# A change to a kernel

A Trainium2 kernel in raw Bass. Each change is traced through the code before it is run; then its result is given, and at the end why.

## The inputs

From the reference program:

~~~python
D_MODEL = 1024
BATCH = 1
SEQ = 512
DEPTH = 2
CHUNK = 64
Q_BLOCK = 128
D_FF = 2816
EPS = 1e-6
ROPE_BASE = 10000.0
ROPE_DIM = 32
MLA_HEADS = 8
MLA_Q_RANK = 256
MLA_KV_RANK = 128
MLA_NOPE = 64
MLA_ROPE = ROPE_DIM
MLA_V = 64
GLA_HEADS = 4
GLA_DK = 32
GLA_DV = 64
GLA_GATE_RANK = 16
GLA_TAU = 16.0
RET_HEADS = 4
RET_DK = ROPE_DIM
RET_DV = 64
MLA_WIDTH = MLA_HEADS * MLA_V
GLA_WIDTH = GLA_HEADS * GLA_DV
RET_WIDTH = RET_HEADS * RET_DV
MIX_WIDTH = MLA_WIDTH + GLA_WIDTH + RET_WIDTH
IN_SPLITS = (
    MLA_Q_RANK, MLA_KV_RANK, MLA_ROPE,
    GLA_HEADS * GLA_DK, GLA_HEADS * GLA_DK, GLA_WIDTH,
    GLA_GATE_RANK, GLA_WIDTH,
    RET_HEADS * RET_DK, RET_HEADS * RET_DK, RET_WIDTH,
    RET_WIDTH,
)
D_IN = sum(IN_SPLITS)
kernel_name = "hybrid_mla_gla_retention_macaron"
_drawn_inputs = setup_inputs
def setup_inputs(seed: int = 0) -> dict:
    key = jax.random.key(seed)
    ks = jax.random.split(key, 24)
    f32 = jnp.float32
    nrm = lambda k, shape, fan_in: jax.random.normal(k, shape, f32) * (fan_in ** -0.5)
    gain = lambda k, n: 1.0 + 0.02 * jax.random.normal(k, (DEPTH, n), f32)
    x = jax.random.normal(ks[0], (BATCH, SEQ, D_MODEL), f32)
    offset = jax.random.randint(ks[1], (BATCH, 1), 0, SEQ, dtype=jnp.int32)
    positions = offset + jnp.arange(SEQ, dtype=jnp.int32)[None, :]
    return {
        "x": x,
        "positions": positions,
        "ffn1_pre_g": gain(ks[2], D_MODEL),
        "ffn1_post_g": gain(ks[3], D_MODEL),
        "ffn1_w_gate": nrm(ks[4], (DEPTH, D_MODEL, D_FF), D_MODEL),
        "ffn1_w_up": nrm(ks[5], (DEPTH, D_MODEL, D_FF), D_MODEL),
        "ffn1_w_down": nrm(ks[6], (DEPTH, D_FF, D_MODEL), D_FF),
        "mix_pre_g": gain(ks[7], D_MODEL),
        "mix_post_g": gain(ks[8], D_MODEL),
        "w_in": nrm(ks[9], (DEPTH, D_MODEL, D_IN), D_MODEL),
        "mla_q_norm_g": gain(ks[10], MLA_Q_RANK),
        "mla_w_q_up": nrm(ks[11], (DEPTH, MLA_Q_RANK, MLA_HEADS * (MLA_NOPE + MLA_ROPE)), MLA_Q_RANK),
        "mla_kv_norm_g": gain(ks[12], MLA_KV_RANK),
        "mla_w_kv_up": nrm(ks[13], (DEPTH, MLA_KV_RANK, MLA_HEADS * (MLA_NOPE + MLA_V)), MLA_KV_RANK),
        "gla_w_gate_up": nrm(ks[14], (DEPTH, GLA_GATE_RANK, GLA_HEADS * GLA_DK), GLA_GATE_RANK),
        "gla_b_gate": 0.1 * jax.random.normal(ks[15], (DEPTH, GLA_HEADS * GLA_DK), f32),
        "gla_norm_g": gain(ks[16], GLA_DV),
        "ret_norm_g": gain(ks[17], RET_DV),
        "w_out": nrm(ks[18], (DEPTH, MIX_WIDTH, D_MODEL), MIX_WIDTH),
        "ffn2_pre_g": gain(ks[19], D_MODEL),
        "ffn2_post_g": gain(ks[20], D_MODEL),
        "ffn2_w_gate": nrm(ks[21], (DEPTH, D_MODEL, D_FF), D_MODEL),
        "ffn2_w_up": nrm(ks[22], (DEPTH, D_MODEL, D_FF), D_MODEL),
        "ffn2_w_down": nrm(ks[23], (DEPTH, D_FF, D_MODEL), D_FF),
    }
def setup_inputs(seed=0):
    import zlib
    import numpy as np
    out = dict(_drawn_inputs(seed))
    spreads = {}
    factors = {'mla_q_norm_g': 8.0,
     'mla_kv_norm_g': 7.035,
     'gla_norm_g': 14.664,
     'ret_norm_g': 15.744,
     'ffn2_pre_g': 3.818,
     'ffn2_post_g': 5.538}
    for name, (base, spread) in spreads.items():
        noise = np.random.default_rng([zlib.crc32(name.encode()), seed]).standard_normal(out[name].shape)
        drawn = base * np.exp(spread * noise) if base else spread * noise
        out[name] = __import__('jax').numpy.asarray(drawn.astype(out[name].dtype))
    for name, factor in factors.items():
        out[name] = (out[name] * factor).astype(out[name].dtype)
    return out
~~~

## The kernel

This version passes the check below. Parts that the changes do not touch are left out, as marked.

~~~python
from contextlib import ExitStack
import concourse.bass as bass
from concourse import mybir
ALU = mybir.AluOpType
ACT = mybir.ActivationFunctionType
F32 = mybir.dt.float32
F32R = mybir.dt.float32r
I32 = mybir.dt.int32
AX_X = mybir.AxisListType.X
P = 128
SEQ = 512
D = 1024
DT = D // P
DEPTH = 2
FF = 2816
FT = FF // P
CHUNK = 64
NCHUNK = SEQ // CHUNK
BLK = SEQ // P
EPS = 1e-6
TAU = 16.0
HEADS = 8
NOPE, ROPE, DV = 64, 32, 64
# ... lines 24 to 26 left out
GV = GH * DV
# ... lines 28 to 30 left out
IN_PAIRS, OUT_PAIRS = 8, 4
MIX_PAIRS = IN_PAIRS + OUT_PAIRS
PAIRS = 2 * FFN_PAIRS + MIX_PAIRS
SLAB = 8 * P
STAGES = 3 * DEPTH
SHARES = (0.5, 1.0, 0.5)
# ... lines 37 to 56 left out
BLOCK = KH * P
# ... lines 58 to 65 left out
QK_BANK, LIN_BANKS, OUT_BANK = 0, (1, 6), 7
RING = (2, 3, 4, 5)
STEPS = HEADS * BLK
AHEAD = 3
EXP_AHEAD = 2
# ... lines 71 to 77 stand in the diff
    if i == 1:
        return 3 if stage % 3 == 2 else 1
# ... lines 80 to 95 left out
def hybrid_trunk(nc, x_in, positions, stream, gains_in, norm_gains, w_q_up, w_kv_up, w_gate_up, b_gate, consts, out):
    ctx = ExitStack()
    with ctx:
        def sb(name, shape, dt=F32, stack=ctx):
            return stack.enter_context(nc.sbuf_tensor(name, shape, dt))
        per_layer, ahead = {}, {}
        def sem(name, times, before=0):
            made = ctx.enter_context(nc.semaphore(name))
            per_layer[made], ahead[made] = times, before
            return made
        def counter(layer):
            def due(semaphore, n):
                return layer * per_layer[semaphore] + n + ahead[semaphore]
            return due
        ps = ctx.enter_context(nc.psum_tensor("ps", [P, 8, 512], F32))
# ... lines 111 to 132 left out
        ident = sb("ident", [P, P])
# ... lines 134 to 143 left out
        rstd = sb("rstd", [P, 32])
# ... lines 145 to 150 left out
        total = sb("total", [P, 2, 2 * BLK])
        share = sb("share", [P, 2, BLK])
# ... lines 153 to 173 left out
        with ExitStack() as summing:
# ... lines 175 to 180 stand in the diff
        heads = sb("heads", [P, 4, SEQ])
        gq, gk, rq, rk = (heads[:, t, :] for t in range(4))
        v_tok = sb("v_tok", [P, BLK, 2 * GV])
        gates = [gate, up, f_first, gate3]
        cos = sb("cos", [P, SEQ])
        sin = sb("sin", [P, SEQ])
# ... lines 187 to 192 stand in the diff
        const = sb("const", [P, CONSTS])
        sb("const_end", [P, 8])
        zg = sb("zg", [P, SEQ])
        eb = sb("eb", [P, SEQ])
        enb = sb("enb", [P, SEQ])
        kf = sb("kf", [P, SEQ])
        kb = sb("kb", [P, SEQ])
# ... lines 200 to 204 left out
        qT = sb("qT", [P, 2, SEQ])
# ... lines 206 to 211 stand in the diff
        decay = const[:, C_DEC:C_DEC + GH * P].rearrange("p (h i) -> p h i", h=GH)
# ... lines 213 to 218 left out
        head_sel = const[:, C_HSEL:C_HSEL + 2]
# ... lines 220 to 225 stand in the diff
        def wH(slot):
# ... lines 227 to 238 left out
        pair_done = sem("pair_done", 0)
# ... lines 240 to 259 left out
        mean_ready = sem("mean_ready", 1)
# ... lines 261 to 266 stand in the diff
        t3_made = sem("t3_made", 0)
# ... lines 268 to 294 left out
        out_stored = sem("out_stored", 0)
# ... lines 296 to 302 stand in the diff
        sine_ready = sem("sine_ready", 2)
# ... lines 304 to 308 left out
        latent_ready = sem("latent_ready", 3)
        wqH_ready = sem("wqH_ready", 1)
# ... lines 311 to 316 stand in the diff
        cum_ready = sem("cum_ready", 1)
# ... lines 318 to 335 left out
        o_kept = sem("o_kept", BLK)
# ... lines 337 to 344 left out
        vm_psum = sem("vm_psum", BLK)
# ... lines 346 to 349 left out
        k_psum = sem("k_psum", HEADS // 2)
# ... lines 351 to 359 left out
        share_ready = sem("share_ready", HEADS // 2)
        share_spread = sem("share_spread", HEADS // 2)
# ... lines 362 to 365 left out
        def _(sp):
            def load_pair(p):
                sp.dma_start(raw[:, p % 2, :], stream[p]).then_inc(landed[p % 2], 16)
            def load_norm_gains(k):
                for j, row in enumerate((2 * k, 2 * k + 1)):
                    if 1 < row < 2 * STAGES + 1:
                        sp.dma_start(norm_g[:, j, :], norm_gains[row].partition_broadcast(P)).then_inc(norm_g_landed, 16)
            sp.dma_start(x[:, 0, :], x_in[:, 0, :]).then_inc(x_landed[0], 16)
            sp.dma_start(norm_g[0:1, 1, :], norm_gains[1:2]).then_inc(row_landed, 16)
            sp.dma_start(ident[:], consts[:, C_ID:C_ID + P]).then_inc(ident_landed, 16)
            sp.dma_start(x[:, 1, :], x_in[:, 1, :]).then_inc(x_landed[1], 16)
            load_pair(0)
            for b in range(2, BLK):
                sp.dma_start(x[:, b, :], x_in[:, b, :]).then_inc(x_landed[b], 16)
            load_pair(1)
            sp.dma_start(gains_all[:], gains_in.rearrange("l p g -> p l g")).then_inc(gains_landed, 16)
            for stage in range(STAGES):
                base, pairs = first_pair_of(stage), MIX_PAIRS if stage % 3 == 1 else FFN_PAIRS
                for p in range(base, base + pairs):
                    if p < 2:
                        continue
                    sp.wait_ge(wH_ready, p - 1)
                    sp.wait_ge(wL_ready, p - 1)
                    if p == base + FT + 6:
                        sp.wait_ge(pair_done, base + FT + 2)
                        load_norm_gains(stage + 1)
                    load_pair(p)
# ... lines 393 to 398 stand in the diff
                sp.dma_start(out[:, b, :], x[:, b, :]).then_inc(out_stored, 16)
            sp.wait_ge(out_stored, 16 * BLK)
        @block.tensor
        def _(pe):
            mm = nc.tensor.matmul
# ... lines 404 to 409 left out
            def three(dst, wh, wl, xh, xl, start, stop):
                mm(dst, wh, xh, start=start, stop=False)
                mm(dst, wh, xl, start=False, stop=False)
                return mm(dst, wl, xh, start=False, stop=stop)
# ... lines 414 to 422 left out
            def half_pair(slot, banks, half, widths, middle):
                tok = slice(half * SEQ // 2, (half + 1) * SEQ // 2)
                for k in range(DT):
                    if k in middle:
                        turn_block(*middle[k])
                    for j in range(2):
                        at = j * SLAB + k * P
# ... lines 430 to 433 left out
            def first_half(base):
                tok = slice(0, SEQ // 2)
                def part(w, xs, start, stop):
                    for k in range(DT):
                        for j in range(2):
                            at = j * SLAB + k * P
# ... lines 440 to 464 left out
            for layer in range(DEPTH):
                due = counter(layer)
                def tiles_pair(p, slot, banks, middle=None):
                    wait_pair(p)
                    for k in range(DT):
                        if k == DT // 2 and middle is not None:
                            middle()
                        for j in range(2):
                            at = j * SLAB + k * P
# ... lines 474 to 476 left out
                def down_tile(slot, d, held, first, last_pair):
                    b, half = divmod(d, 2)
                    tok = slice(b * P, (b + 1) * P)
                    for j in range(2):
                        cols = slice(j * SLAB + half * SEQ, j * SLAB + (half + 1) * SEQ)
# ... lines 482 to 549 left out
                def mixer(stage, base):
                    def pair(i, banks, **kw):
                        tiles_pair(base + i, i % 2, banks, **kw)
                    def values_pair(i, banks):
                        s = i % 2
                        wait_pair(base + i)
                        for b in range(BLK):
                            dst = ps[:, banks[b // 2], (b % 2) * GV:(b % 2 + 1) * GV]
                            for k in range(DT):
                                at, tok = k * GV, slice(b * P, (b + 1) * P)
# ... lines 560 to 576 left out
                    pe.wait_ge(in_kept, due(in_kept, 8))
                    mm(ps[:, 6, :], ones_row[:], sq[:, 0, :], start=True, stop=False)
                    mm(ps[:, 6, :], ones_row[:], sq[:, 1, :], start=False, stop=True)
                    mm(ps[:, 0, :], ones_row[:], acc[:], start=True, stop=True).then_inc(latent_summed, 1)
                    pe.wait_ge(in_kept, due(in_kept, 6))
                    values_pair(5, (4, 5))
                    pe.wait_ge(log_ready, due(log_ready, 1))
                    for b in range(BLK):
                        last = mm(ps[:, 7, b * P:(b + 1) * P], zg[:, b * P:(b + 1) * P], tri, start=True, stop=True)
# ... lines 586 to 589 left out
                    mm(ps[:, 5, :], rot, rq[:], start=True, stop=True).then_inc(rot_ready, 1)
                    def rotate_rk():
# ... lines 592 to 598 stand in the diff
                    for b in range(BLK):
                        last = nc.tensor.transpose(ps[:, 6, b * P:(b + 1) * P], zg[:, b * P:(b + 1) * P], ident[:])
                    last.then_inc(kt_psum, 1)
                    pe.wait_ge(ret_ready, due(ret_ready, 1))
                    for b in range(BLK):
# ... lines 604 to 612 stand in the diff
                        elif h >= 4:
                            pe.wait_ge(share_kept, due(share_kept, h // 2 - 1))
# ... lines 615 to 617 left out
                        if h == 0:
                            pe.wait_ge(wqL_ready, due(wqL_ready, 1))
                            pe.wait_ge(mqL_ready, due(mqL_ready, 1))
                        for k in range(2):
                            at = (k * HEADS + h) * P
                            last = three(ps[:, QK_BANK, :], WH[:, 0, at:at + P], WL[:, 0, at:at + P],
                                         mq_parts[:, k, :], mq_parts[:, 2 + k, :], k == 0, k == 1)
                        last.then_inc(q_psum, 1)
# ... lines 626 to 633 stand in the diff
                        for c in range(2 if b < BLK - 1 else 1):
                            rows = slice(c * CHUNK, (c + 1) * CHUNK)
                            mm(ps[:, LIN_BANKS[c], 0:GV], kt_gla[rows, b, :], v_tok[rows, b, 0:GV], start=True, stop=True)
                            last = mm(ps[:, LIN_BANKS[c], GV:2 * GV], kt_ret[rows, b, :], v_tok[rows, b, GV:2 * GV],
# ... lines 638 to 657 left out
                    def linear_values(b):
                        pe.wait_ge(gr_ready, due(gr_ready, b + 1))
                        pe.wait_ge(low_kept, due(low_kept, b + 1))
                        for kind, (attn, state) in enumerate(((attn_g, s_gla), (attn_r, s_ret))):
                            for h in range(GH):
                                rows = slice(DV * (h % 2), DV * (h % 2 + 1))
                                at = (2 * kind + h // 2) * P
# ... lines 665 to 667 left out
                                for c in range(2):
# ... lines 669 to 671 left out
                                    last = mm(ps[rows, LIN_BANKS[1], at + c * CHUNK:at + (c + 1) * CHUNK],
                                              state[:, n - 1, h * DV:(h + 1) * DV],
# ... lines 674 to 676 left out
                    def linear_squares(t):
                        pe.wait_ge(o_sq, due(o_sq, t + 1))
                        for c in range(BLK):
                            last = mm(ps[:, LIN_BANKS[0], t * 8 + 2 * c:t * 8 + 2 * c + 2], sq[:, t % 2, c * P:(c + 1) * P],
# ... lines 681 to 695 stand in the diff
                            state_parts(n + 2)
                        elif n < NORM_STEP:
                            b, part = divmod(n - LIN_STEP, PARTS)
                            if part == 0:
                                linear_scores(b)
                            elif part == PARTS - 1:
                                linear_values(b)
                        elif NORM_STEP < n <= NORM_STEP + 2:
                            for t in range(2):
                                linear_squares(2 * (n - NORM_STEP - 1) + t)
                        elif GATE_STEP <= n < GATE_STEP + 4:
                            linear_spread(n - GATE_STEP)
# ... lines 708 to 727 left out
                    def values(p):
# ... lines 729 to 732 left out
                        for kk in range(b + 1):
                            for e in range(2):
                                last = mm(ps[e * DV:(e + 1) * DV, OUT_BANK, b * P:(b + 1) * P],
                                          v_mla[:, kk, (h + e) * DV:(h + e + 1) * DV],
                                          p_of[(2 * p + e) % 3][:, kk * P:(kk + 1) * P], start=kk == 0, stop=kk == b)
                        last.then_inc(valued, 1)
                    def spread_shares(i):
                        pe.wait_ge(share_ready, due(share_ready, i + 1))
                        if i < HEADS // 2 - 1:
# ... lines 742 to 759 stand in the diff
                    mm(ps[:, LIN_BANKS[0], :], twice[NOPE:QK, :], krgg[NOPE:QK, :], start=True,
# ... lines 761 to 770 left out
                    for n in range(STEPS):
# ... lines 772 to 775 left out
                        if n < LIN_STEP:
                            linear(n)
                        if i < HEADS // 2:
                            if n % 8 == 0:
                                make_q(2 * i)
                            elif n % 8 == 2:
# ... lines 782 to 791 stand in the diff
                            if n + AHEAD == STEPS:
                                pe.wait_ge(o_normed, due(o_normed, 4))
                                pe.wait_ge(headsL_ready, due(headsL_ready, 2))
                                wait_pair(base + IN_PAIRS)
                            down_tile(0, MIX_START[n + AHEAD - STEPS], mixed(0), True, False)
                    values(STEPS // 2 - 1)
                    for d in MIX_REST:
                        if d == QK_BANK:
                            pe.wait_ge(share_kept, due(share_kept, HEADS // 2))
                        if d == OUT_BANK:
                            pe.wait_ge(heads_scaled, due(heads_scaled, HEADS // 2))
                        last = down_tile(0, d, mixed(0), True, False)
                    last.then_inc(pair_done, 1)
                    pe.wait_ge(headsL_ready, due(headsL_ready, HEADS // 2))
# ... lines 806 to 811 left out
        def _(act):
            af = nc.scalar.activation
            steps = [0]
            for layer in range(DEPTH):
                due = counter(layer)
                def link(instruction):
                    steps[0] += 1
                    instruction.then_inc(act_step, 1)
                    act.wait_ge(act_step, due(act_step, steps[0]))
                def high(p, m, raw_slot, slot, done):
# ... lines 822 to 826 left out
                def high_half(base, i, j):
                    act.wait_ge(landed[(base + i) % 2], 16 * ((base + i) // 2 + 1))
                    act.wait_ge(pair_done, base + i - 1)
                    half = slice(j * SLAB, (j + 1) * SLAB)
# ... lines 831 to 962 left out
                def mixer(stage, base):
# ... lines 964 to 1002 left out
                    af(eb[:], ps[:, 7, :], ACT.Exp).then_inc(exp_ready, 1)
                    af(enb[:], ps[:, 7, :], ACT.Exp, scale=-1.0).then_inc(exp_ready, 1)
                    for n in range(NCHUNK):
                        tok = slice(n * CHUNK, (n + 1) * CHUNK)
# ... lines 1007 to 1012 left out
                    act.wait_ge(pair_done, base + 7)
                    act.wait_ge(mix_landed, due(mix_landed, 16 * 7))
                    af(WH[:, 0, :], wq[:].rearrange("p k c -> p (k c)"), ACT.Copy).then_inc(wqH_ready, 1)
                    for t in range(4):
                        if t == 2:
# ... lines 1018 to 1025 stand in the diff
                    act.wait_ge(kt_psum, due(kt_psum, 2))
                    af(kt_ret[:].rearrange("p b f -> p (b f)"), ps[:, 7, :], ACT.Copy).then_inc(kt_kept, 1)
                    def keep_q(h):
# ... lines 1029 to 1032 left out
                        af(q_of[h % 4][r, :], ps[r, QK_BANK, :], ACT.Copy).then_inc(q_kept, 1)
                    def keep_k(i):
                        act.wait_ge(k_psum, due(k_psum, i + 1))
                        if i >= 2:
                            act.wait_ge(scored, due(scored, (i - 1) * 8))
                        for h in (2 * i, 2 * i + 1):
                            r = nope_rows(h)
                            af(k_of[h % 4][r, :], ps[r, QK_BANK, :], ACT.Copy).then_inc(k_kept, 1)
                    def exps(m):
                        width = (head_and_block(m)[1] + 1) * P
                        act.wait_ge(top_ready, due(top_ready, m + 1))
                        if m >= 16 and m % 8 == 0:
                            act.wait_ge(share_ready, due(share_ready, m // 8 - 1))
# ... lines 1046 to 1066 left out
                    def linear(n):
                        if LIN_STEP <= n < NORM_STEP:
                            b, part = divmod(n - LIN_STEP, PARTS)
                            if part == 0:
                                act.wait_ge(gated_scored, due(gated_scored, b + 1))
                                if b >= 1:
                                    act.wait_ge(gr_used, due(gr_used, b))
                                up_scores = ps[:, LIN_BANKS[1], 0:GV].rearrange("p (h i) -> p h i", h=GH)
                                for c in range(2):
                                    r = slice(c * CHUNK, (c + 1) * CHUNK)
                                    last = af(attn_g[r, :, r], up_scores[r], ACT.Copy)
                                last.then_inc(up_kept, 1)
                            elif part == PARTS - 1:
                                act.wait_ge(gr_used, due(gr_used, b + 1))
                                af(heads[:, :, b * P:(b + 1) * P],
                                   ps[:, LIN_BANKS[1], :].rearrange("p (t i) -> p t i", t=4), ACT.Copy).then_inc(o_kept, 1)
                        elif NORM_STEP <= n < NORM_STEP + 2:
                            if n == NORM_STEP:
                                act.wait_ge(o_kept, due(o_kept, BLK))
                            for t in range(2 * (n - NORM_STEP), 2 * (n - NORM_STEP) + 2):
                                if t >= 2:
                                    act.wait_ge(o_sq_used, due(o_sq_used, t - 1))
                                af(sq[:, t % 2, :], heads[:, t, :], ACT.Square).then_inc(o_sq, 1)
                        elif GATE_STEP + 2 <= n < GATE_STEP + 6:
                            t = n - GATE_STEP - 2
                            act.wait_ge(o_gated, due(o_gated, t + 1))
                            af(xH[:, 4 + t, :], heads[:, t, :], ACT.Copy).then_inc(gatedH_ready, 1)
# ... lines 1094 to 1143 left out
        def _(dve):
# ... lines 1145 to 1150 left out
            for layer in range(DEPTH):
                due = counter(layer)
                def link(instruction):
                    steps[0] += 1
                    instruction.then_inc(dve_step, 1)
                    dve.wait_ge(dve_step, due(dve_step, steps[0]))
# ... lines 1157 to 1161 left out
                def low_half(base, i, j):
                    if j == 0:
                        dve.wait_ge(wH_ready, base + i + 1)
                    half = slice(j * SLAB, (j + 1) * SLAB)
                    last = tt(WL[:, i % 2, half], raw[:, (base + i) % 2, half], WH[:, i % 2, half].bitcast(F32),
                              ALU.subtract)
                    if j:
                        last.then_inc(wL_ready, 1)
# ... lines 1170 to 1333 left out
                def mixer(stage, base):
# ... lines 1335 to 1338 left out
                    def keep(bank, dst, r0=0, r1=P):
                        nc.vector.tensor_copy(dst[r0:r1], ps[r0:r1, bank, :]).then_inc(in_kept, 1)
# ... lines 1341 to 1367 left out
                    stt(zg[:], ps[:, 7, :], 0.0, kf[:], ALU.min, ALU.subtract).then_inc(log_ready, 1)
# ... lines 1369 to 1373 left out
                    for j in range(2):
                        stt(mq[:, j, :], mq[:, j, :], gains_all[:, layer, G_Q + j:G_Q + j + 1], sq[:, 0, :], ALU.mult,
                            ALU.mult).then_inc(latent_ready, 1)
                    stt(ckv[:], ckv[:], gains_all[:, layer, G_KV:G_KV + 1], acc[:], ALU.mult, ALU.mult).then_inc(latent_ready, 1)
                    dve.wait_ge(exp_ready, due(exp_ready, 3))
                    tt(kf[:], gk[:], enb[:], ALU.mult).then_inc(k_ready, 1)
                    tt(kb[:], gk[:], eb[:], ALU.mult).then_inc(k_ready, 1)
                    tt(zg[:], zg[:], gk[:], ALU.mult).then_inc(k_ready, 1)
                    def turn(i, t, bank, r0, r1):
                        dve.wait_ge(rot_ready, due(rot_ready, i + 1))
                        tmp = prob[r0:r1, 0, :]
# ... lines 1385 to 1393 stand in the diff
                    dve.wait_ge(mqH_ready, due(mqH_ready, 1))
                    tt(mq_parts[:, 2:4, :], mq[:], mq_parts[:, 0:2, :].bitcast(F32), ALU.subtract).then_inc(mqL_ready, 1)
                    dve.wait_ge(rope_ready, due(rope_ready, 1))
                    link(turn(0, rq, 5, 0, P))
                    link(turn(1, rk, 7, 0, P))
# ... lines 1399 to 1407 stand in the diff
                    dve.wait_ge(kpe_ready, due(kpe_ready, 1))
                    def turn_q(h):
# ... lines 1410 to 1413 left out
                        tt(q_of[h % 4][r, :], ps[r, QK_BANK, :], cos[r, :], ALU.mult).then_inc(q_ready, 1)
                    def add_states(b):
                        dve.wait_ge(ds_ready, due(ds_ready, b + 1))
                        for c in range(2 if b < BLK - 1 else 1):
# ... lines 1418 to 1422 left out
                            else:
                                at = n * CHUNK + CHUNK - 1
# ... lines 1425 to 1444 left out
                    def decayed(b):
# ... lines 1446 to 1448 left out
                        scores = ps[:, LIN_BANKS[0], GV:2 * GV].rearrange("p (h i) -> p h i", h=GH)
                        for c in range(2):
# ... lines 1451 to 1456 stand in the diff
                        if t < 3:
# ... lines 1458 to 1461 left out
                        stt(heads[:, t, :], heads[:, t, :], gains_all[:, layer, g:g + 1], ps[:, LIN_BANKS[t % 2], :], ALU.mult,
                            ALU.mult).then_inc(o_normed, 1)
                    def linear(n):
                        if n < LIN_STEP:
                            add_states(n + 2)
                        elif n < NORM_STEP:
                            b, part = divmod(n - LIN_STEP, PARTS)
                            if part == 0:
                                decayed(b)
                            elif part == 1:
                                keep_low(b)
                        elif n == NORM_STEP + 2:
                            dve.wait_ge(col_ready, due(col_ready, 1))
# ... lines 1475 to 1484 stand in the diff
                        s = ps[:, RING[m % 4], :]
                        link(nc.vector.memset(s[0:CHUNK, width - CHUNK:width], MASKED))
                        link(nc.vector.reduce_max(top[:, m % 4:m % 4 + 1], s[:, 0:width], AX_X))
                        ts(minus_top[:, m % 4:m % 4 + 1], top[:, m % 4:m % 4 + 1], -(QK ** -0.5), None,
                           ALU.mult).then_inc(top_ready, 1)
                    def invert_totals(i):
# ... lines 1491 to 1498 stand in the diff
                        if i:
                            dve.wait_ge(headsL_ready, due(headsL_ready, i))
                        tt(head_out, ps[:, OUT_BANK, :], head_share, ALU.mult).then_inc(heads_scaled, 1)
# ... lines 1502 to 1534 left out
        def _(pool):
# ... lines 1536 to 1551 left out
            for layer in range(DEPTH):
# ... lines 1553 to 1599 left out
                pool.wait_ge(pair_done, base + IN_PAIRS)
# ... lines 1601 to 1603 left out
                def queries(b):
                    if b >= 2:
                        pool.wait_ge(gr_used, due(gr_used, b - 1))
                    tok = slice(b * P, (b + 1) * P)
                    for kind, (q, decays) in enumerate(((gq, eb), (gq, enb), (rq, None))):
                        for h in range(GH):
                            r = slice(h * DK, (h + 1) * DK)
                            if decays is not None:
                                last = nc.gpsimd.tensor_tensor(qx[r, kind, b % 2, h, :], q[r, tok], decays[r, tok], ALU.mult)
                            else:
                                last = nc.gpsimd.tensor_tensor(
                                    qx[r, kind, b % 2, h, :].rearrange("p (c i) -> p c i", c=2),
                                    q[r, tok].rearrange("p (c i) -> p c i", c=2),
# ... lines 1617 to 1622 stand in the diff
                    queries(b)
                def low_heads(i):
                    pool.wait_ge(headsH_ready, due(headsH_ready, i + 1))
                    nc.gpsimd.tensor_tensor(xL[:, i, :], head_out, xH[:, i, :].bitcast(F32),
                                            ALU.subtract).then_inc(headsL_ready, 1)
# ... lines 1628 to 1631 left out
                def low_gated(t):
                    pool.wait_ge(gatedH_ready, due(gatedH_ready, t + 1))
                    nc.gpsimd.tensor_tensor(xL[:, 4 + t, :], heads[:, t, :], xH[:, 4 + t, :].bitcast(F32),
                                            ALU.subtract).then_inc(gatedL_ready, 1)
                pool.wait_ge(gate_silu, due(gate_silu, 4))
                for t in range(4):
                    pool.wait_ge(o_normed, due(o_normed, t + 1))
                    nc.gpsimd.tensor_tensor(heads[:, t, :], heads[:, t, :], gates[t][:], ALU.mult).then_inc(o_gated, 1)
# ... lines 1640 to 1647 left out
def pack(np, inputs):
# ... lines 1649 to 1653 left out
    for l in range(DEPTH):
# ... lines 1655 to 1665 left out
        at = np.cumsum([0, 256, 128, 32, 128, 128, 256, 16, 256, 128, 128, 256, 256])
# ... lines 1667 to 1677 left out
    cols = [inputs[n].reshape(DEPTH, -1, P) for n in ("mla_q_norm_g", "mla_kv_norm_g")]
# ... lines 1679 to 1703 left out
    same = p // CHUNK == i // CHUNK
    c[:, C_ID:C_ID + P] = np.eye(P)
    c[:, C_TRI:C_TRI + P] = (same & (p <= i)) / TAU
    half = ROPE // 2
# ... lines 1708 to 1737 left out
~~~

## The check

Each version is built for the chip and then run in the instruction-level simulator with its race detector on. The run must end, and the outputs must be finite and agree with the reference within bounds. A version can fail by a data race, a semaphore race, a deadlock, NaN or inf, wrong values, a read of memory that it has not written, or a refusal by the build. The simulator fills memory that was never written with NaN and refuses most reads of bytes that still belong to an earlier tile.

## Change 1, to the kernel above

~~~diff
--- before.py
+++ after.py
@@ -71,7 +71,7 @@
 LIN_STEP = 2
 PARTS = 3
 NORM_STEP = LIN_STEP + PARTS * BLK
-GATE_STEP = NORM_STEP + 6
+GATE_STEP = NORM_STEP + 7
 def slot_of(stage, i):
     if i == 0:
         return 2
@@ -175,6 +175,10 @@
             sb("t_head", [P, 2, SEQ], F32, summing)
             T = sb("T", [P, 4, KH, HALF], F32, summing)
         x_late = squares[:].rearrange("p a (k i) -> p (a k) i", i=HALF)
+        with ExitStack() as keys:
+            wkH = sb("wkH", [P, SEQ], F32R, keys)
+            ckvH = sb("ckvH", [P, SEQ], F32R, keys)
+            ckvL = sb("ckvL", [P, SEQ], F32R, keys)
         mq = sb("mq", [P, 2, SEQ])
         ckv = sb("ckv", [P, SEQ])
         krgg = sb("krgg", [P, SEQ])
@@ -187,6 +191,8 @@
         with ExitStack() as queries:
             mq_parts = sb("mq_parts", [P, 4, SEQ], F32R, queries)
         wq = sb("wq", [P, 2, HEADS * P])
+        with ExitStack() as low_part:
+            wkvL = sb("wkvL", [P, HEADS * (NOPE + DV)], F32R, low_part)
         wkv = sb("wkv", [P, HEADS * (NOPE + DV)])
         wgu = sb("wgu", [P, GH * DK])
         bias = sb("bias", [P, GH * DK])
@@ -206,6 +212,8 @@
         kT = sb("kT", [P, 2, SEQ])
         v_mla = sb("v_mla", [P, BLK, HEADS * DV])
         prob = sb("prob", [P, 3, SEQ])
+        with ExitStack() as values_part:
+            wvH = sb("wvH", [P, HEADS * DV], F32R, values_part)
         probT = sb("probT", [P, 2, SEQ])
         tri = const[:, C_TRI:C_TRI + P]
         rot = const[:, C_ROT:C_ROT + P]
@@ -220,6 +228,8 @@
         inv_freq = const[:, C_INV:C_INV + 1]
         q_of = (qT[:, 0, :], qT[:, 1, :], acc[:], q_spare[:])
         k_of = (kT[:, 0, :], kT[:, 1, :], sin[:], zg[:])
+        share_wide = krgg[:]
+        roots_wide = (eb[:], enb[:], kf[:], kb[:])
         head_share, head_out = (t[:].rearrange("p b f -> p (b f)") for t in (kt_gla, kt_ret))
         p_of = (probT[:, 0, :], probT[:, 1, :], ks_ret[:])
         further = {3: W3, 4: W4, 5: W5}
@@ -261,6 +271,7 @@
         rstd_ready = sem("rstd_ready", 1)
         spread_ready = sem("spread_ready", 1)
         o_spread = sem("o_spread", 3)
+        widened = sem("widened", 4)
         silu_ready = sem("silu_ready", 0)
         h_ready = sem("h_ready", 0)
         x_late_ready = sem("x_late_ready", 0)
@@ -296,7 +307,7 @@
         pool_passed = sem("pool_passed", 0)
         dve_passed = sem("dve_passed", 0)
         mix_landed = sem("mix_landed", 16 * 7)
-        in_kept = sem("in_kept", 12)
+        in_kept = sem("in_kept", 8)
         v_kept = sem("v_kept", 2)
         gate_silu = sem("gate_silu", 4)
         angle_ready = sem("angle_ready", 1)
@@ -311,6 +322,10 @@
         wqL_ready = sem("wqL_ready", 1)
         mqH_ready = sem("mqH_ready", 1)
         mqL_ready = sem("mqL_ready", 1)
+        wkvH_ready = sem("wkvH_ready", 2)
+        wkvL_ready = sem("wkvL_ready", 2)
+        ckvH_ready = sem("ckvH_ready", 1)
+        ckvL_ready = sem("ckvL_ready", 1)
         z_ready = sem("z_ready", 1)
         soft_ready = sem("soft_ready", 1)
         log_ready = sem("log_ready", 1)
@@ -393,6 +408,7 @@
                 if stage % 3 == 1:
                     sp.wait_ge(q_psum, HEADS * (stage // 3 + 1))
                     sp.wait_ge(k_psum, HEADS // 2 * (stage // 3 + 1))
+                    sp.wait_ge(share_spread, HEADS // 2 * (stage // 3 + 1))
                     load_norm_gains(stage + 1)
             for b in range(BLK):
                 sp.wait_ge(x_ready, BLK * (STAGES - 1) + b + 1)
@@ -592,7 +608,7 @@
                         pe.wait_ge(exp_ready, due(exp_ready, 3))
                         mm(ps[:, 7, :], rot, rk[:], start=True, stop=True).then_inc(rot_ready, 1)
                     pair(7, (2, 3), middle=rotate_rk)
-                    pe.wait_ge(in_kept, due(in_kept, 10))
+                    pe.wait_ge(gate_silu, due(gate_silu, 2))
                     mm(ps[0:QK, 1, :], rot[NOPE:QK, 0:QK], krgg[NOPE:QK, :], start=True, stop=True).then_inc(rot_ready, 1)
                     pe.wait_ge(k_ready, due(k_ready, 3))
                     pe.wait_ge(latent_ready, due(latent_ready, 3))
@@ -604,9 +620,9 @@
                         last = nc.tensor.transpose(ps[:, 7, b * P:(b + 1) * P], ks_ret[:, b * P:(b + 1) * P], ident[:])
                     last.then_inc(kt_psum, 1)
                     def make_values(b):
-                        mm(ps[:, RING[b], :], ckv[:, b * P:(b + 1) * P],
-                           wkv[:, HEADS * NOPE:],
-                           start=True, stop=True).then_inc(vm_psum, 1)
+                        tok = slice(b * P, (b + 1) * P)
+                        three(ps[:, RING[b], :], ckvH[:, tok], ckvL[:, tok], wvH[:], wkvL[:, HEADS * NOPE:],
+                              True, True).then_inc(vm_psum, 1)
                     def make_q(h):
                         if h % 2:
                             pe.wait_ge(k_kept, due(k_kept, h + 1))
@@ -626,8 +642,11 @@
                     def make_k(i):
                         pe.wait_ge(q_kept, due(q_kept, 2 * i + 1))
                         pe.wait_ge(q_ready, due(q_ready, 2 * i + 1))
-                        mm(ps[:, QK_BANK, :], wkv[:, 2 * i * NOPE:(2 * i + 2) * NOPE],
-                           ckv[:], start=True, stop=True).then_inc(k_psum, 1)
+                        if i == 0:
+                            pe.wait_ge(wkvL_ready, due(wkvL_ready, 2))
+                        cols = slice(2 * i * NOPE, (2 * i + 2) * NOPE)
+                        three(ps[:, QK_BANK, :], wkH[:, cols], wkvL[:, cols], ckvH[:], ckvL[:],
+                              True, True).then_inc(k_psum, 1)
                     def state_parts(b):
                         if b:
                             pe.wait_ge(state_ready, due(state_ready, b))
@@ -681,15 +700,12 @@
                                       head_sel, start=True, stop=True)
                         last.then_inc(o_sq_used if t < 3 else col_ready, 1)
                     def linear_spread(t):
-                        if t == 0:
-                            pe.wait_ge(rstd_ready, due(rstd_ready, 1))
+                        pe.wait_ge(widened, due(widened, t + 1))
                         if t >= 2:
                             pe.wait_ge(o_normed, due(o_normed, t - 1))
                         for c in range(BLK):
-                            for h in range(2):
-                                at = t * 8 + 2 * c + h
-                                last = mm(ps[h * DV:(h + 1) * DV, LIN_BANKS[t % 2], c * P:(c + 1) * P],
-                                          rstd[:, at:at + 1].broadcast_to([P, DV]), ident[:], start=True, stop=True)
+                            tok = slice(c * P, (c + 1) * P)
+                            last = nc.tensor.transpose(ps[:, LIN_BANKS[t % 2], tok], roots_wide[t][:, tok], ident[:])
                         last.then_inc(o_spread if t < 3 else spread_ready, 1)
                     def linear(n):
                         if n < LIN_STEP:
@@ -742,18 +758,17 @@
                             pe.wait_ge(q_kept, due(q_kept, 2 * i + 4))
                             pe.wait_ge(q_ready, due(q_ready, 2 * i + 4))
                         for b in range(BLK):
-                            for e in range(2):
-                                at = 2 * b + e
-                                last = mm(ps[e * DV:(e + 1) * DV, QK_BANK, b * P:(b + 1) * P],
-                                          share[:].rearrange("p a b -> p (a b)")[:, at:at + 1].broadcast_to([P, DV]),
-                                          ident[:], start=True, stop=True)
+                            tok = slice(b * P, (b + 1) * P)
+                            last = nc.tensor.transpose(ps[:, QK_BANK, tok], share_wide[:, tok], ident[:])
                         last.then_inc(share_spread, 1)
                     def mixed(i):
                         return [(xH[:, 2 * i + a, :], xL[:, 2 * i + a, :]) for a in range(2)]
+                    pe.wait_ge(wkvL_ready, due(wkvL_ready, 1))
+                    pe.wait_ge(ckvL_ready, due(ckvL_ready, 1))
                     make_values(2)
                     make_values(3)
                     make_q(0)
-                    pe.wait_ge(in_kept, due(in_kept, 12))
+                    pe.wait_ge(gate_silu, due(gate_silu, 4))
                     make_values(0)
                     make_values(1)
                     pe.wait_ge(kpe_ready, due(kpe_ready, 1))
@@ -782,10 +797,10 @@
                                 make_k(i)
                             elif n % 8 == 4:
                                 make_q(2 * i + 1)
+                        if n >= LIN_STEP:
+                            linear(n)
                         if n % 8 == 7:
                             spread_shares(i - 1)
-                        if n >= LIN_STEP:
-                            linear(n)
                         if n + AHEAD < STEPS:
                             scores(n + AHEAD)
                         else:
@@ -1018,8 +1033,14 @@
                             act.wait_ge(latent_ready, due(latent_ready, 2))
                             act.wait_ge(wqL_ready, due(wqL_ready, 1))
                             af(mq_parts[:, 0:2, :], mq[:], ACT.Copy).then_inc(mqH_ready, 1)
-                        act.wait_ge(in_kept, due(in_kept, 9 + t))
-                        af(gates[t][:], gates[t][:], ACT.Silu).then_inc(gate_silu, 1)
+                            af(wvH[:], wkv[:, HEADS * NOPE:], ACT.Copy).then_inc(wkvH_ready, 1)
+                            act.wait_ge(mqL_ready, due(mqL_ready, 1))
+                            act.wait_ge(latent_ready, due(latent_ready, 3))
+                            af(ckvH[:], ckv[:], ACT.Copy).then_inc(ckvH_ready, 1)
+                            af(wkH[:], wkv[:, 0:HEADS * NOPE], ACT.Copy).then_inc(wkvH_ready, 1)
+                        if t % 2 == 0:
+                            act.wait_ge(pair_done, base + 7 + t // 2)
+                        af(gates[t][:], ps[:, t, :], ACT.Silu).then_inc(gate_silu, 1)
                     af(table_column[:], minus_half[:, 0:1], ACT.Exp)
                     act.wait_ge(kt_psum, due(kt_psum, 1))
                     af(kt_gla[:].rearrange("p b f -> p (b f)"), ps[:, 6, :], ACT.Copy).then_inc(kt_kept, 1)
@@ -1385,9 +1406,6 @@
                         link(tt(t[r0:r1, :], t[r0:r1, :], cos[r0:r1, :], ALU.mult))
                         link(tt(tmp, ps[r0:r1, bank, :], sin[r0:r1, :], ALU.mult))
                         return tt(t[r0:r1, :], t[r0:r1, :], tmp, ALU.add)
-                    dve.wait_ge(pair_done, base + 7)
-                    keep(0, gates[0])
-                    keep(1, gates[1])
                     dve.wait_ge(wqH_ready, due(wqH_ready, 1))
                     tt(WL[:, 0, :], wq[:].rearrange("p k c -> p (k c)"), WH[:, 0, :].bitcast(F32),
                        ALU.subtract).then_inc(wqL_ready, 1)
@@ -1399,9 +1417,8 @@
                     tt(ks_ret[:].rearrange("p (n i) -> p n i", n=NCHUNK), rk.rearrange("p (n i) -> p n i", n=NCHUNK),
                        k_dec.rearrange("p (o i) -> p o i", o=1).broadcast_to([P, NCHUNK, CHUNK]),
                        ALU.mult).then_inc(ret_ready, 1)
-                    dve.wait_ge(pair_done, base + 8)
-                    keep(2, gates[2])
-                    keep(3, gates[3])
+                    dve.wait_ge(ckvH_ready, due(ckvH_ready, 1))
+                    tt(ckvL[:], ckv[:], ckvH[:].bitcast(F32), ALU.subtract).then_inc(ckvL_ready, 1)
                     link(turn(2, krgg, 1, NOPE, QK))
                     ts(cos[ROPE:NOPE, :], sin[ROPE:NOPE, :], sign[ROPE:NOPE, :], None, ALU.mult)
                     ts(cos[QK:P, :], sin[QK:P, :], sign[QK:P, :], None, ALU.mult).then_inc(kpe_ready, 1)
@@ -1451,6 +1468,13 @@
                             r = slice(c * CHUNK, (c + 1) * CHUNK)
                             last = tt(attn_r[r, :, r], scores[r], decay[r, :, r], ALU.mult)
                         last.then_inc(gr_ready, 1)
+                    def widen(t):
+                        if t == 0:
+                            dve.wait_ge(o_kept, due(o_kept, BLK))
+                            dve.wait_ge(rstd_ready, due(rstd_ready, 1))
+                        nc.vector.tensor_copy(roots_wide[t].rearrange("p (a i) -> p a i", i=DV),
+                                              rstd[:, t * 8:t * 8 + 8].rearrange("p (a o) -> p a o", o=1).broadcast_to(
+                                                  [P, 2 * BLK, DV])).then_inc(widened, 1)
                     def normed_output(t):
                         if t == 0:
                             dve.wait_ge(o_kept, due(o_kept, BLK))
@@ -1475,10 +1499,12 @@
                             ts(mean[:], ps[:, LIN_BANKS[0], 0:32], 1.0 / DV, EPS, ALU.mult, ALU.add).then_inc(mean_ready, 1)
                         if n in (23, 24):
                             low_half(base, IN_PAIRS, n - 23)
+                        if GATE_STEP - 1 <= n < GATE_STEP + 3:
+                            widen(n - GATE_STEP + 1)
                         if GATE_STEP <= n < GATE_STEP + 4:
                             normed_output(n - GATE_STEP)
-                        if n in (GATE_STEP + 9, GATE_STEP + 10):
-                            low_half(base, IN_PAIRS + 1, n - GATE_STEP - 9)
+                        if n in (28, 29):
+                            low_half(base, IN_PAIRS + 1, n - 28)
                     def tops(m):
                         width = (head_and_block(m)[1] + 1) * P
                         dve.wait_ge(scored, due(scored, m + 1))
@@ -1491,8 +1517,10 @@
                         dve.wait_ge(exped, due(exped, 8 * (i + 1)))
                         if i:
                             dve.wait_ge(share_spread, due(share_spread, i))
-                        nc.vector.reciprocal(share[:].rearrange("p a b -> p (a b)"),
-                                             total[:, i % 2, :]).then_inc(share_ready, 1)
+                        link(nc.vector.reciprocal(share[:].rearrange("p a b -> p (a b)"), total[:, i % 2, :]))
+                        nc.vector.tensor_copy(share_wide.rearrange("p (a i) -> p a i", i=DV),
+                                              share[:].rearrange("p a (b o) -> p (a b) o", o=1).broadcast_to(
+                                                  [P, 2 * BLK, DV])).then_inc(share_ready, 1)
                     def scale_heads(i):
                         dve.wait_ge(valued, due(valued, BLK * (i + 1)))
                         dve.wait_ge(share_kept, due(share_kept, i + 1))
@@ -1617,6 +1645,12 @@
                                     q_dec[r, :].rearrange("p (o i) -> p o i", o=1).broadcast_to([DK, 2, CHUNK]), ALU.mult)
                     last.then_inc(qr_ready, 1)
                 pool.wait_ge(mix_landed, due(mix_landed, 16 * 7))
+                for j, high in ((1, wvH), (0, wkH)):
+                    half = slice(j * SEQ, (j + 1) * SEQ)
+                    pool.wait_ge(wkvH_ready, due(wkvH_ready, 2 - j))
+                    nc.gpsimd.tensor_tensor(wkvL[:, half], wkv[:, half], high[:].bitcast(F32),
+                                            ALU.subtract).then_inc(wkvL_ready, 1)
+                pool.wait_ge(wkvL_ready, due(wkvL_ready, 2))
                 pool.wait_ge(exp_ready, due(exp_ready, 3))
                 pool.wait_ge(ret_ready, due(ret_ready, 1))
                 for b in range(BLK):
~~~

### Trace

1. The hunks in order.
 - `GATE_STEP` goes from 20 to 21 (`NORM_STEP` = 2+3·4 = 14).
 - `wkH`, `ckvH`, `ckvL` (2 KiB each) are stacked under `mq`, `ckv`.
 - `wkvL` (4 KiB) lies under `wkv`, and `wvH` (2 KiB) under `probT`.
 - `share_wide` is `krgg`; `roots_wide` is `eb, enb, kf, kb`.
 - New semaphores: `widened`, `wkvH_ready`, `wkvL_ready`, `ckvH_ready`, `ckvL_ready`. `in_kept` goes from 12 to 8.
 - SP gains a `share_spread` wait before `load_norm_gains`.
 - PE: `gate_silu` replaces `in_kept` 10 and 12; `make_values` and `make_k` use `three`; both spreads become transposes; `linear` moves before `spread_shares`.
 - Act: copies `wvH`, `ckvH`, `wkH`; Silu reads banks 0 to 3.
 - DVE: four keeps removed; `ckvL`, `widen`, the share copy added; `low_half` of pair 9 moves to n = 28, 29.
 - Pool: makes `wkvL`.

2. Overlays. Each new stack closes before the next allocation, so the bytes are reused. `mq` is [P,2,512] fp32, 4096 bytes, equal to `wkH` plus `ckvH`. `ckv` is 2048 bytes, equal to `ckvL`. `wkvL` and `wkv` are both 4096 bytes. `wvH` covers `probT[:, 0, :]`. No stack is larger than what follows it, so SBUF does not grow.

3. Does `ckvH` overwrite `mq` while it is read? The last readers are `mqH` on Act and `mqL` on DVE. Act waits `mqL_ready` 1 before `ckvH`, and `wkH` comes after the same wait. `latent_ready` 3 covers the write of `ckv`. DVE waits `ckvH_ready` and writes `ckvL` over `ckv` with the same pattern, element on element. Nothing printed reads `ckv` as fp32 afterwards, since both makers now use the parts. This closes.

4. `wkvL` in place. Act increments `wkvH_ready` at `wvH` (1) and `wkH` (2). Pool's loop has j=1 waiting for 2−1 = 1 with `wvH`, then j=0 waiting for 2 with `wkH`. Pool's first trip writes columns 512 to 1023 while Act may still read 0 to 511: disjoint. The second trip starts after `wkH` is complete. PE waits `wkvL_ready` 1 for values and 2 at `make_k(0)`. Act has waited `mix_landed` 16·7, and so has Pool. The operands are SBUF only, as GpSimd requires.

5. The products. Values: `three(dst, ckvH, ckvL, wvH, wkvL[:, 512:])` gives high·high, high·low and low·high of `ckv.T @ wkv`. Keys: `wkH[:, cols]`, with cols 0:128 at i=0 and 384:512 at i=3, fit 512. `start` is true only on the first matmul and each output is 512 fp32, one bank, so the Trainium skill's PSUM rule on the first matmul of a group holds.

6. `wvH` under `probT`. Is a transposed probability written before the values matmuls read `wvH`? All four `make_values` precede the step loop on PE, and the Trainium skill's TensorE page has matmuls complete in program order, so a probability kept after a later PE transpose follows them. In layer 1 Act writes `wvH` after `pair_done`, which follows layer 0's `values`. The `probT` writers themselves are in left-out lines.

7. Gates. Pair 6 fills banks 0 and 1 (the removed keeps read them after `pair_done` base+7), pair 7 fills 2 and 3. Act at t=0 waits base+7 and at t=2 base+8, and reads `ps[:, t, :]`. PE's rewrite of bank 1 waits `gate_silu` 2; `make_q(0)` in bank 0 follows it; `make_values(0)` and `(1)` in banks 2 and 3 follow `gate_silu` 4. `make_values(2)` and `(3)` use 4 and 5; DVE's read of bank 5 in `turn(0, ...)` is linked before `ret_ready`, which PE waited for. No bank is shared at once in the printed lines.

8. The removed DVE wait on `pair_done` base+7 also guarded `WL[:, 0, :]`, read by pair 6. Act waits base+7 before `wqH`, and DVE waits `wqH_ready`. The order is kept transitively. `in_kept` loses exactly the four keeps, 12−4 = 8, and the printed waits now reach 8 at most.

9. Cycle among Act, DVE, Pool and PE? Act t=0,1 need only pair 6. At t=2 Act needs `wqL`, then `mqL`; DVE supplies both before any wait on `ckvH`. DVE then needs rotations 1 and 2, the second in the middle of pair 7 behind `exp_ready` 3, which Act issued earlier. DVE waits `ckvH_ready`, which needs `mqL` and `latent_ready` 3, both issued earlier on DVE. `turn(2)` needs PE after `gate_silu` 2, given at t=1. Pool needs `pair_done` base+8 and `wkvH_ready` 2. PE then meets `wkvL_ready` and `ckvL_ready`. No cycle.

10. Spread arithmetic. `roots_wide[t]` holds at column 64a+i the value `rstd[:, 8t+a]`. The transpose of block c gives partition m, column i = `rstd[i, 8t+2c+m//64]`, as the old broadcast matmul did. For shares, `share` [P,2,4] flattened gives a = 2b+e, the same index. All shapes are [P,8,64] against 512 columns, and the transposes are fp32 into PSUM with `ident`.

11. Are `eb, enb, kf, kb` free at `widen(0)`, n=20? DVE waits `o_kept` 4, which Act gives after `gr_used` 4, hence after PE's `linear_values(3)`, which followed the scores and Pool's queries. `add_states` reads are DVE's own and end at n=1, unlinked printed readers aside. `rstd_ready` is waited. Bank 1's mean was read before `rstd_ready`, bank 6 was released by `o_kept`.

12. Steps by hand. DVE n=20: `widen(0)`; n=21: `widen(1)`, `normed_output(0)`; n=22: `widen(2)`, output 1; n=23: `widen(3)`, output 2; n=24: output 3. PE n=21 needs `widened` 1; n=23 needs `widened` 3 and `o_normed` 1; n=24 needs 4 and 2. All were issued at or before the DVE step that could block. At n=23 PE issues `linear_spread(2)` before waiting for the share. At n=7 `linear_values(1)` needs DVE up to n=6; n=15 needs Act's squares of n=14.

13. `share_wide`. The reciprocal is linked, so the copy's read of `share` waits for it. That matters, because the Trainium skill's VectorE page says DRAIN does not order a same-engine read-after-write. `share_ready` comes on the copy, later than the read of `total`. Rewriting waits `share_spread` i. PE's last `krgg` matmul precedes the loop. The norm-gain DMA waits `share_spread` 4 per layer, reached at n=31, and out-pair loads precede that wait, so SP does not block PE. If those gains share bytes with `mq`, `ckv`, `krgg`, then `k_psum` and `share_spread` cover every reader.

14. Does the extra `link` upset `dve_step`? `steps[0]` and the wait use the same count; the constant's declaration is in left-out lines. The Act counterpart keeps `steps` outside the layer loop, where the count runs on and the per-layer term would be zero. No printed constant disagrees.

15. `low_half` of pair 9 at n=28, 29 waits `wH_ready` base+10. Act's `high_half` steps are left out. That copy needs only `pair_done` base+8, and raw data loaded after `wL_ready` base+8, which was reached before this mixer's out pairs. `WL[:, 1]` was last read by pair 7. Whether Act's step lies early enough rests on unseen lines.

16. Weighing. No printed line yields a fault. The riskiest access is Act's write of `ckvH` over `mq`, closed by `act.wait_ge(mqL_ready, due(mqL_ready, 1))`; next is `share_wide` over `krgg` against the norm-gain DMA, closed by SP's `share_spread` wait. What remains is hidden aliasing of the gate buffers and `probT`, and Act's step for pair 9. The forecast is a pass.

Verdict before the run: it passes the check (chance of passing: 80 in 100).

### Result

The version passed the check. It also gave the right result on a Trainium2 chip.

## Why change 1 passed

A near version failed with a data race:

~~~text
RaceCondition: Serialization hazard (Pool instruction with Q7 core 2 reading SBUF partitions 32-47 then Pool instruction with Q7 core 0 reading SBUF partitions 32-47): the earlier instruction is Pool instruction #101 and engine Pool is only synchronized with Pool instructions through #99 when the current instruction issues; two Q7 cores both reading, or both writing, the same 16 SBUF partitions at the same time can corrupt data and hang the Pool engine (seen on trn2 hardware). Make the Pool engine wait for the earlier instruction's completion before it issues the current one.
Earlier instruction:
[cut]
~~~

From that version to this one (the hunks that bear on the fault; 10 others are left out):

~~~diff
--- before.py
+++ after.py
@@ -1642,4 +1651,5 @@
                     nc.gpsimd.tensor_tensor(wkvL[:, half], wkv[:, half], high[:].bitcast(F32),
                                             ALU.subtract).then_inc(wkvL_ready, 1)
+                pool.wait_ge(wkvL_ready, due(wkvL_ready, 2))
                 pool.wait_ge(exp_ready, due(exp_ready, 3))
                 pool.wait_ge(ret_ready, due(ret_ready, 1))
~~~

The change most easily breaks on the Pool queue. The two new subtractions into `wkvL[:, half]` start at partition 0 and span all 128 partitions, so Q7 core 2 serves partitions 32-47. The queries that follow use `r = slice(h * DK, (h + 1) * DK)`. At h = 1 the operand starts at partition 32, so core 0 serves partitions 32-47.

Queue order does not separate these accesses. The Trainium skill's GPSIMD page says consecutive Pool instructions are not a barrier between cores. The message gives the stricter rule that decides the case: two cores both reading the same 16 partitions also need a completion wait.

The line that keeps it right is `pool.wait_ge(wkvL_ready, due(wkvL_ready, 2))`. Each subtraction increments `wkvL_ready` once, so the value 2 means both are complete. In the printed hunk that line is the only one that differs; ten other hunks are left out. Its message has core 2 then core 0 on partitions 32-47, with Pool synchronized through #99 while the earlier instruction is #101. Instruction #101 is likely the second subtraction, and the later one likely an h = 1 query; the message does not name the lines. The waits on `exp_ready` and `ret_ready` concern Act and DVE work and complete no Pool subtraction.

The trace in hindsight. The forecast was right, but it did not rest on the place where the near version broke. Step 4 followed `wkvH_ready` and the operands of the subtractions, yet no step tested them against the following `queries(b)` reads, and step 1 left out the added Pool wait.

Steps 3, 4, 7 and 13 close real overlay, bank and reuse risks. Steps 6, 14, 15 and 16 admit reliance on left-out lines: the `probT` writers, the `dve_step` declaration, Act's step for pair 9, and hidden aliases. Steps 9 and 12 also rely on them, for the third `exp_ready` increment and for the value of `i`. The pass settles those doubts for the simulator's check; the chip run shows a right result.

To carry over. When full-width Pool instructions are added before Pool instructions whose operands start at another partition, map the Q7 cores from each start partition and look for a completion wait between them, even if both only read the shared partitions.
